# A change to a kernel

A Trainium2 kernel in raw Bass. Each change is traced through the code before it is run; then its result is given, and at the end why.

## The inputs

From the reference program:

~~~python
D_MODEL = 1024
BATCH = 1
SEQ = 256
DEPTH = 1
DEC_BATCH = 1
DEC_SEQ = 512
PAST_LEN = 128
MIX_WIDTH = D_MODEL
HG_HEADS = 4
HG_KEY_DIM = 128
HG_VAL_DIM = (MIX_WIDTH // 2) // HG_HEADS
HG_FWIDTH = HG_HEADS * HG_KEY_DIM
HG_WIDTH = HG_HEADS * HG_VAL_DIM
HG_CHUNK = 64
DA_HEADS = 4
DA_QK_DIM = 64
DA_VAL_DIM = 2 * DA_QK_DIM
DA_QK_WIDTH = DA_HEADS * 2 * DA_QK_DIM
DA_WIDTH = DA_HEADS * DA_VAL_DIM
ROT_DIM = DA_QK_DIM // 4
ROPE_THETA = 500000.0
Q_BLOCK = 128
N_EXPERTS = 16
CAPACITY_FACTOR = 2
D_FF = 2816
NORM_EPS = 1e-6
IN_WIDTHS = (HG_FWIDTH, HG_FWIDTH, HG_FWIDTH, HG_WIDTH, HG_WIDTH, DA_QK_WIDTH, DA_QK_WIDTH, DA_WIDTH)
IN_WIDTH = HG_FWIDTH * 3 + HG_WIDTH * 2 + DA_QK_WIDTH * 2 + DA_WIDTH
kernel_name = "hymba_hgrn2_diffattn_ec_moe_encoder"
_drawn_inputs = setup_inputs
def setup_inputs(seed: int = 0) -> dict:
    key = jax.random.key(seed)
    ks = jax.random.split(key, 20)
    def nrm(k, shape, scale):
        return jax.random.normal(k, shape, jnp.float32) * scale
    def gain(k, shape):
        return 1.0 + 0.02 * jax.random.normal(k, shape, jnp.float32)
    return {
        "x_prompt": nrm(ks[0], (BATCH, SEQ, D_MODEL), 1.0),
        "x_sample": nrm(ks[1], (DEC_BATCH, DEC_SEQ, D_MODEL), 1.0),
        "norm1_w": gain(ks[2], (DEPTH, D_MODEL)),
        "w_in": nrm(ks[3], (DEPTH, D_MODEL, IN_WIDTH), D_MODEL ** -0.5),
        "hg_lb_fwd": nrm(ks[4], (DEPTH + 1, HG_FWIDTH), 0.1),
        "hg_lb_bwd": nrm(ks[5], (DEPTH + 1, HG_FWIDTH), 0.1),
        "hg_norm_w": gain(ks[6], (DEPTH, HG_VAL_DIM)),
        "q_norm_w": gain(ks[7], (DEPTH, DA_QK_DIM)),
        "k_norm_w": gain(ks[8], (DEPTH, DA_QK_DIM)),
        "lambda_q1": nrm(ks[9], (DEPTH, DA_QK_DIM), 0.1),
        "lambda_k1": nrm(ks[10], (DEPTH, DA_QK_DIM), 0.1),
        "lambda_q2": nrm(ks[11], (DEPTH, DA_QK_DIM), 0.1),
        "lambda_k2": nrm(ks[12], (DEPTH, DA_QK_DIM), 0.1),
        "subln_w": gain(ks[13], (DEPTH, DA_VAL_DIM)),
        "w_out": nrm(ks[14], (DEPTH, MIX_WIDTH, D_MODEL), MIX_WIDTH ** -0.5),
        "norm2_w": gain(ks[15], (DEPTH, D_MODEL)),
        "router_w": nrm(ks[16], (DEPTH, D_MODEL, N_EXPERTS), D_MODEL ** -0.5),
        "w1": nrm(ks[17], (DEPTH, N_EXPERTS, D_MODEL, D_FF), D_MODEL ** -0.5),
        "w3": nrm(ks[18], (DEPTH, N_EXPERTS, D_MODEL, D_FF), D_MODEL ** -0.5),
        "w2": nrm(ks[19], (DEPTH, N_EXPERTS, D_FF, D_MODEL), D_FF ** -0.5),
    }
def setup_inputs(seed=0):
    import zlib
    import numpy as np
    out = dict(_drawn_inputs(seed))
    spreads = {}
    factors = {'hg_lb_fwd': 8.0,
     'hg_lb_bwd': 8.0,
     'hg_norm_w': 4.407,
     'q_norm_w': 3.783,
     'k_norm_w': 4.399,
     'lambda_q1': 5.688,
     'lambda_k1': 8.0,
     'subln_w': 3.867,
     'norm2_w': 4.108,
     'lambda_q2': 7.163,
     'lambda_k2': 8.0}
    for name, (base, spread) in spreads.items():
        noise = np.random.default_rng([zlib.crc32(name.encode()), seed]).standard_normal(out[name].shape)
        drawn = base * np.exp(spread * noise) if base else spread * noise
        out[name] = __import__('jax').numpy.asarray(drawn.astype(out[name].dtype))
    for name, factor in factors.items():
        out[name] = (out[name] * factor).astype(out[name].dtype)
    return out
~~~

## The kernel

This version passes the check below. Parts that the changes do not touch are left out, as marked.

~~~python
from contextlib import ExitStack
import numpy as np
import concourse.bass as bass
from concourse import mybir
F32 = mybir.dt.float32
F32R = mybir.dt.float32r
U32 = mybir.dt.uint32
U8 = mybir.dt.uint8
ALU = mybir.AluOpType
ACT = mybir.ActivationFunctionType
AX = mybir.AxisListType
P = 128
D = 1024
KT = D // P
PROMPT, SAMPLE = 256, 512
T = PROMPT + SAMPLE
TILES = T // P
PROMPT_TILES = PROMPT // P
HEADS = 4
HW = HEADS * P
EPS = 1e-6
QK_DIM = 64
LAM_INIT = 0.2
HC = 256
PIECES = 8 * HW // HC
FM_PIECES = 3 * HW // HC
ORDER = [2, 3, 4, 5, 0, 1]
SAMPLE_TILES = 4
FIRST_TILE = [2, 2, 2, 2, 0, 0]
KEY_TILES = [4, 4, 4, 4, 2, 2]
FM_UNITS = 3 * HEADS
TM_UNITS = (PIECES - FM_PIECES) * TILES
COLUMNS = [0, 1, 2, 3, 4, 5, 10, 11, 12, 13, 6, 7, 8, 9, 14, 15]
QK_UNITS = 4 * TILES
QK_HALVES = QK_UNITS // 3
QK_BUFS = 3
HG_PIECES = (6, 7)
LEVELS = [64, 32, 16, 8, 4, 2, 1]
NL = len(LEVELS)
STEPS = 1 + NL
GROUP = 2
PREPS = [(step, g * GROUP + i) for g in range(HEADS // GROUP) for step in range(STEPS + 1) for i in range(GROUP)]
LUS = [u for u in PREPS if u[0] < STEPS]
KEY_BUFS = 3
SPARSE = 8
PREP_AT = [3 * (i + 1) for i in range(SPARSE)] + [26 + i * 34 // 28 for i in range(len(PREPS) - SPARSE)]
LU_AT = [PREP_AT[PREPS.index(u)] for u in LUS]
PRODUCTS = {2: 0, 4: 384, 8: 576, 16: 672, 32: 720, 64: 744}
STAGES = 4
STATE_UNITS = [(0, 0), (1, 1), (0, 2), (1, 5), (0, 3), (1, 4), (0, 4), (1, 3)]
ATT_UNITS = TILES * HEADS
GLA_AT = 2
OUT_AT = 12
# ... lines 54 to 61 stand in the diff
FT = FF // P
CAP_P, CAP_S = 2 * PROMPT // EXPERTS, 2 * SAMPLE // EXPERTS
CAPS = [CAP_S, CAP_P]
WIDTHS = [SAMPLE, PROMPT]
SAMPLE_ROUNDS = CAP_S // 8
ROUNDS_DURING = 4
SLOTS = CAP_P + CAP_S
BLOCK_W = [1024, 1024, 768]
BLOCK_AT = [0, 1024, 2048]
BLOCK_KT = [[3, 3, 2], [3, 3, 2], [4, 4]]
NB = len(BLOCK_W)
UP = [(b, m, sum(BLOCK_KT[b][:i]), n) for b in range(NB) for m in range(2) for i, n in enumerate(BLOCK_KT[b])]
W2_KT = [3, 2, 3, 3, 3, 2, 3, 3]
W2_AT = [sum(W2_KT[:j]) for j in range(len(W2_KT))]
CHUNKS = len(UP) + len(W2_KT)
FIRST = {(b, m): min(c for c, u in enumerate(UP) if u[:2] == (b, m)) for b in range(NB) for m in range(2)}
LAST = {(b, m): max(c for c, u in enumerate(UP) if u[:2] == (b, m)) for b in range(NB) for m in range(2)}
RING = 6
SPLIT = 3
EARLY = 2
CHUNK = 3 * D
HALVES = [[(BLOCK_AT[b] // P + g * BLOCK_W[b] // (2 * P), BLOCK_W[b] // (2 * P)) for g in range(2)] for b in range(NB)]
HID_AT = {LAST[b, 1] + 2 + g: (b, g) for b in range(NB) for g in range(2)}
XE_AT = {len(UP) + 3: 0, len(UP) + 4: 1}
T_PER_EXPERT = 2 * NB + 2
def build(nc, x, norm1, w_in, lbf, lbb, hgw, qw, kw, lams, subw, w_out, norm2, rw, w1, w3, w2,
          ident_d, masks_d, cos_d, sin_d, out, tm_d, qk_d, xt_d):
    perm = ExitStack()
    def sb(stack, name, shape, dt=F32, side="left"):
        return stack.enter_context(nc.sbuf_tensor(name, shape, dt, side=side))
    def sem(name):
        return perm.enter_context(nc.semaphore(name))
    ident = sb(perm, "ident", [P, P])
    norm_w = sb(perm, "head_norm_w", [P, 2, P])
    qk_w = sb(perm, "qk_norm_w", [P, 2, QK_DIM])
    cos = sb(perm, "cos", [P, TILES, 8])
    sin = sb(perm, "sin", [P, TILES, 8])
    lam4 = sb(perm, "lambda_rows", [P, 4, QK_DIM])
    lam_p = sb(perm, "lambda_products", [P, 2, QK_DIM])
    lam_s = sb(perm, "lambda_sums", [P, 2])
    neg_lam = sb(perm, "neg_lambda", [P, 1])
    lb_raw = sb(perm, "lb_raw", [P, 2, 2, HEADS])
    lb_max = sb(perm, "lb_max", [P, 2, HEADS])
    lb = sb(perm, "lb", [P, 2, HEADS])
    one_minus_lb = sb(perm, "one_minus_lb", [P, 2, HEADS])
    token = sb(perm, "token", [SLOTS, EXPERTS], U32)
# ... lines 108 to 117 left out
    exp_sum = sb(perm, "exp_sum", [P, ATT_UNITS, 2])
    exp_r = sb(perm, "exp_r", [P, ATT_UNITS, 2])
    eps_sq = sb(perm, "eps_squares", [P, TILES, HEADS])
    chunk_decay = sb(perm, "chunk_decay", [P, HEADS, 2, TILES])
    left0, right = ExitStack(), ExitStack()
    raw_w = sb(left0, "raw_w", [P, KT, HC])
    qk_raw = [sb(left0, f"qk_raw{i}", [P, 3, HC]) for i in range(QK_BUFS)]
    stage = [sb(left0, f"stage{i}", [P, HC]) for i in range(STAGES)]
    sq = [sb(left0, f"sq{i}", [P, HC]) for i in range(2)]
    first = ExitStack()
    x_in = sb(first, "x_in", [P, TILES, D])
    x_scaled = sb(first, "x_scaled", [P, TILES, D])
    norm1_bc = sb(first, "norm1_bc", [P, D])
    first.close()
    left0.close()
    mixed_stack = ExitStack()
    mixed = sb(mixed_stack, "mixed", [P, TILES, D])
    gla = ExitStack()
    gate = sb(gla, "gate", [P, HEADS, 2, T])
    keys = sb(gla, "keys", [P, HEADS, 2, T])
    q_fm = sb(gla, "q_fm", [P, HEADS, T])
    att_t = sb(gla, "att_t", [P, HEADS, T])
    lev = ExitStack()
    masks = sb(lev, "masks", [P, NL, P], U8)
    rope_t = sb(lev, "rope_t", [P, 4, 3, 4, 8])
    before = ExitStack()
    q_sig = [sb(before, f"q_sigmoid{i}", [P, T]) for i in range(2)]
    masks_f = sb(before, "masks_f", [P, NL, P])
    before.close()
    products = sb(lev, "products", [P, GROUP, 2, T])
    key_mix = [sb(lev, f"key_mix{i}", [P, T]) for i in range(KEY_BUFS)]
    lev.close()
    states = sb(gla, "states", [P, len(STATE_UNITS), HW])
    gla.close()
    xh = sb(right, "x_high", [P, KT, T], F32R, "right")
    xlo = sb(right, "x_low", [P, KT, T], F32R, "right")
    wh, wl = [None, None], [None, None]
    for i in (1, 0):
        wh[i] = sb(right, f"w_high{i}", [P, KT, HC], F32R, "right")
        wl[i] = sb(right, f"w_low{i}", [P, KT, HC], F32R, "right")
    right.close()
    att = ExitStack()
    v_tm = sb(att, "v_tm", [P, TILES, HW], side="right")
    av = sb(att, "av", [P, TILES, HW], side="right")
    probs = [sb(att, f"probs{i}", [P, 2, 512], side="right") for i in range(PROBS)]
# ... lines 163 to 172 stand in the diff
    wol = sb(outp, "wo_low", [P, KT, D], F32R)
# ... lines 174 to 185 stand in the diff
    lmax = sb(outp, "logit_max", [P, TILES])
    lexp = sb(outp, "logit_exp", [P, TILES, EXPERTS])
    lsum = sb(outp, "logit_sum", [P, TILES])
    aff = sb(outp, "affinity", [P, TILES, EXPERTS])
    aff_t = [[sb(outp, f"affinity_t{g}{i}", [EXPERTS, WIDTHS[g]]) for i in range(2)] for g in range(2)]
    top = [sb(outp, f"top_values{g}", [EXPERTS, CAPS[g]]) for g in range(2)]
    top_i = [sb(outp, f"top_tokens{g}", [EXPERTS, CAPS[g]], U32) for g in range(2)]
    slot_gate = sb(outp, "slot_gate", [EXPERTS, SLOTS])
    slot_token = [sb(outp, f"slot_token{g}", [EXPERTS, (CAP_S, SLOTS)[g]]) for g in range(2)]
    outp.close()
    mixed_stack.close()
    moe = ExitStack()
    ring = [sb(moe, f"ring{i}", [P, CHUNK], side="right") for i in range(RING)]
    hid = sb(moe, "hid", [SLOTS, FF])
    hid_h = sb(moe, "hid_high", [P, FT, SLOTS], F32R)
    hid_l = sb(moe, "hid_low", [P, FT, SLOTS], F32R)
    xe = sb(moe, "xe", [SLOTS, D])
    xeh = sb(moe, "xe_high", [P, KT, SLOTS], F32R)
    xel = sb(moe, "xe_low", [P, KT, SLOTS], F32R)
    y_sb = sb(moe, "y_rows", [SLOTS, D])
    ch = [sb(moe, f"chunk_high{i}", [P, CHUNK], F32R) for i in (2, 0, 1)]
    ch = ch[1:] + ch[:1]
    cl = [sb(moe, f"chunk_low{i}", [P, CHUNK], F32R) for i in range(SPLIT)]
    pair = [perm.enter_context(nc.psum_tensor(f"pair{i}", [P, 1024], F32)) for i in range(4)]
    PA, PB, PC, PD = pair
    ident_in = sem("ident_in")
    norm1_in = sem("norm1_in")
    consts_in = sem("consts_in")
    lb_in = sem("lb_in")
    masks_in = sem("masks_in")
    masks_done = sem("masks_done")
    norm2_in = sem("norm2_in")
    x_tile_in = [sem(f"x_tile_in{i}") for i in range(TILES)]
    w_in_sem = [sem(f"w_piece_in{i}") for i in range(2)]
    table_in = sem("table_input")
    x_mean = sem("x_mean_squares")
    setup_v = sem("setup_v")
    setup_a = sem("setup_a")
    x_sq = sem("x_sq")
    x_std = sem("x_std")
    x_rstd = sem("x_rstd")
    xs_ready = sem("xs_ready")
    x_t = sem("x_t")
    xh_done = sem("xh_done")
    xl_done = sem("xl_done")
    wh_done = sem("w_high_done")
    wl_done = sem("w_low_done")
    fm_mm = sem("fm_mm")
    fm_act = sem("fm_act")
    q_done = sem("q_done")
    f_done = sem("f_done")
    k_done = sem("k_done")
    tm_mm = sem("tm_mm")
    tm_ev = sem("tm_ev")
    stage_full = sem("stage_full")
    stage_out = [sem(f"stage_out{i}") for i in range(STAGES)]
    sq_full = sem("sq_full")
    sq_used = sem("sq_used")
    prep_done = sem("level_prepared")
    prod_done = sem("block_products")
    key_mixed = sem("keys_mixed")
# ... lines 247 to 257 stand in the diff
    qk_t = sem("qk_transposed")
    qk_ev = sem("qk_evacuated")
    kd_t = sem("kdec_transposed")
    kd_ev = sem("kdec_evacuated")
    u_mm = sem("update_mm")
    s_done = sem("state_done")
    sc_mm = sem("scores_mm")
    mx_done = sem("score_max")
    ex_done = sem("score_exp")
    pd_v = sem("probs_v")
    pd_rdy = sem("probs_ready")
    pt_mm = sem("probs_transposed")
    pt_ev = sem("probs_t_evacuated")
    pv_mm = sem("pv_mm")
    ao_ev = sem("attention_out")
    go_mm = sem("gla_mm")
    go_ev = sem("gla_out")
    o_sq = sem("out_squares")
    o_red = sem("out_squares_used")
    g_sq = sem("gla_squares")
    g_red = sem("gla_squares_used")
    o_std = sem("out_std")
    o_v = sem("out_v")
    o_eps = sem("out_eps_squares")
    wo_in = [sem(f"wo_in{i}") for i in range(2)]
    woh_done = sem("wo_high_done")
    wol_done = sem("wo_low_done")
    xa_in = [sem(f"x_again_in{i}") for i in range(2)]
    hg_in = [sem(f"hg_in{i}") for i in range(2)]
    mix_v = sem("mix_v")
    mix_rdy = sem("mix_ready")
    mt_mm = sem("mix_transposed")
    mth_done = sem("mix_high_done")
    mtl_done = sem("mix_low_done")
    wo_mm = sem("wo_mm")
    h_done = sem("h_done")
    h_sq = sem("h_squares")
    h_out = [sem(f"h_out{t}") for t in range(TILES)]
    h_mean = sem("h_mean_squares")
    h_std = sem("h_std")
    h_rstd = sem("h_rstd")
    rw_done = sem("router_w_scaled")
    xt_done = sem("xt_done")
    xt_out = sem("xt_out")
    ht_mm = sem("h_transposed")
    ht_a = sem("h_t_first_half_evacuated")
# ... lines 304 to 311 left out
    slots_v = sem("slots_filled")
    slots_t = sem("slots_transposed")
    route_done = sem("route_done")
    raw_in = [sem(f"chunk_in{i}") for i in range(RING)]
    ch_done = sem("chunk_high_done")
    cl_done = sem("chunk_low_done")
    early_low = sem("early_chunk_low_done")
    used = sem("chunks_used")
    silu_done = sem("silu_done")
    hid_done = sem("hid_done")
    t_mm = sem("t_mm")
    th_done = sem("t_high_done")
    tl_done = sem("t_low_done")
    xe_in = sem("xe_in")
    y_ev = sem("y_evacuated")
    y_out = sem("y_scattered")
    y_free = sem("y_rows_free")
    NCONST = 7
    def tile(t):
        return slice(t * P, (t + 1) * P)
    def mixes_to(i):
        return sum(1 for step, _ in LUS[:i + 1] if step > 0)
    def products_to(i):
        step, h = PREPS[i]
        return sum(1 for s, _ in PREPS[:PREPS.index((step - 1, h)) + 1] if 1 <= s < STEPS)
    def across(buf, h, m, t=None):
        at = buf[:, h, 0, :]
        t0, n = (0, T) if t is None else (t * P, P)
        return bass.AP(at.tensor, at.offset + t0, [list(at.ap[0]), [2 * m, n // (2 * m)], [T + m, 2], [1, m]])
    def split_slot_free(hc):
        old = hc - 2
        return (fm_mm, 2 * old + 2) if old < FM_PIECES else (tm_mm, TILES * (old - FM_PIECES + 1))
    def scores_of(a):
        return pair[a % 2]
    KDEC, GLA = PC[:, 0:512], PC[:, 512:1024]
    PV, PT = PD[:, 0:512], PD[:, 512:1024]
    LOGITS = PC[:, 512:512 + EXPERTS]
    def mix_bank():
        return PC[:, :].rearrange("p (k n) -> p k n", k=KT)
    def h_bank(half):
        return PD[:, half * 512:(half + 1) * 512].rearrange("p (k n) -> p k n", k=4)
    def chunk_view(buf, c):
        k, n = (UP[c][3], BLOCK_W[UP[c][0]]) if c < len(UP) else (W2_KT[c - len(UP)], D)
        return buf[:, 0:k * n].rearrange("p (k n) -> p k n", k=k)
    def chunk_size(c):
        return UP[c][3] * BLOCK_W[UP[c][0]] if c < len(UP) else W2_KT[c - len(UP)] * D
# ... lines 358 to 366 stand in the diff
            src = (w1, w3)[m].rearrange("e d n -> (e d) n")[bass.ds(e * D + (ahead * D + k0 * P), n * P),
                                                            BLOCK_AT[b]:BLOCK_AT[b] + BLOCK_W[b]]
        else:
            j = c - len(UP)
            src = w2.rearrange("e f n -> (e f) n")[bass.ds(e * FF + (ahead * FF + W2_AT[j] * P), W2_KT[j] * P), :]
        src = src.rearrange("(k p) n -> p k n", p=P)
        sp.dma_start(chunk_view(ring[c % RING], c), src).then_inc(raw_in[c % RING], 16)
    block = perm.enter_context(nc.Block())
    @block.sync
    def _(sp):
        with nc.allow_non_contiguous_dma(reason="small constants in a transposed layout"):
            for i, t in enumerate(ORDER):
                sp.dma_start(x_in[:, t, :], x[tile(t), :]).then_inc(x_tile_in[t], 16)
                if i == 1:
                    sp.dma_start(ident[:, :], ident_d).then_inc(ident_in, 16)
                    sp.dma_start(norm1_bc[:, :], norm1.partition_broadcast(P)).then_inc(norm1_in, 16)
            load_piece(sp, 0)
            for i, w in enumerate((hgw, subw)):
                sp.dma_start(norm_w[:, i, :], w.partition_broadcast(P)).then_inc(consts_in, 16)
            for i, w in enumerate((qw, kw)):
                sp.dma_start(qk_w[:, i, :], w.partition_broadcast(P)).then_inc(consts_in, 16)
            sp.dma_start(cos[:, :, :], cos_d).then_inc(consts_in, 16)
            sp.dma_start(sin[:, :, :], sin_d).then_inc(consts_in, 16)
            sp.dma_start(lam4[:, :, :], lams.partition_broadcast(P)).then_inc(consts_in, 16)
            for i, d_lb in enumerate((lbf, lbb)):
                for r in range(2):
                    sp.dma_start(lb_raw[:, i, r, :], d_lb[r, :].rearrange("(h k) -> k h", k=P)).then_inc(lb_in, 16)
            sp.wait_ge(x_t, TILES)
            sp.dma_start(masks_f[:, :, :], masks_d).then_inc(masks_in, 16)
            for hc in range(FM_PIECES + 1):
                sp.wait_ge(wl_done, hc + 1)
                load_piece(sp, hc + 1)
            for n in range(TM_UNITS + 9):
                if n < TM_UNITS and n % TILES == 1 and FM_PIECES + 2 + n // TILES < PIECES:
                    sp.wait_ge(wl_done, FM_PIECES + 2 + n // TILES)
                    load_piece(sp, FM_PIECES + 2 + n // TILES)
                if n == TM_UNITS - TILES + 1:
# ... lines 404 to 411 stand in the diff
                    sp.wait_ge(stage_full, m + 1)
                    sp.dma_start(tm_d[tile(n % TILES), c0:c0 + HC], stage[m % STAGES][:, :]).then_inc(stage_out[m % STAGES], 16)
                if n >= 8 and (n - 8) % 3 == 0 and (n - 8) // 3 < QK_HALVES:
                    q = (n - 8) // 3
                    piece, half = divmod(q, 2)
                    rows = qk_d[bass.ds((piece // 2 * HEADS + piece % 2 * 2) * P, 2 * P), half * 3 * P:(half + 1) * 3 * P]
                    sp.wait_ge(qk_ev, q + 1)
                    sp.dma_start(rows.rearrange("(j p) n -> p j n", p=P),
# ... lines 420 to 431 stand in the diff
            for k in range(2):
                sp.dma_start(hg[k][:, :], tm_d[tile(ORDER[k]), HW:2 * HW]).then_inc(hg_in[k], 16)
                sp.dma_start(x_again[k][:, :], x[tile(ORDER[k]), :]).then_inc(xa_in[k], 16)
            for k in range(2, KT):
                sp.wait_ge(wol_done, k - 1)
                sp.dma_start(wo_raw[k % 2][:, :], w_out[tile(k), :]).then_inc(wo_in[k % 2], 16)
            sp.wait_ge(o_red, TILES)
            sp.dma_start(norm2_bc[:, :], norm2.partition_broadcast(P)).then_inc(norm2_in, 16)
            sp.dma_start(rw_sb[:, :, :], rw.rearrange("(k p) e -> p k e", p=P)).then_inc(norm2_in, 16)
            with nc.allow_non_contiguous_dma(reason="one vector in a transposed layout"):
                sp.dma_start(norm2_t[:, :], norm2.rearrange("(k p) -> p k", p=P)).then_inc(norm2_in, 16)
            for t in range(TILES):
                if t >= 1:
                    load_chunk(sp, 0, t - 1)
                if t + 2 < TILES:
                    sp.wait_ge(mix_rdy, t + 1)
                    sp.dma_start(hg[t % 2][:, :], tm_d[tile(ORDER[t + 2]), HW:2 * HW]).then_inc(hg_in[t % 2], 16)
                sp.wait_ge(h_done, t + 1)
                sp.dma_start(out[tile(ORDER[t]), :], mixed[:, t, :]).then_inc(h_out[t], 16)
                if t + 2 < TILES:
                    sp.dma_start(x_again[t % 2][:, :], x[tile(ORDER[t + 2]), :]).then_inc(xa_in[t % 2], 16)
                if t >= 1:
                    sp.wait_ge(xt_done, t)
                    sp.dma_start(xt_d[tile(ORDER[t - 1]), :], mixed[:, t - 1, :]).then_inc(xt_out, 16)
            sp.wait_ge(xt_done, TILES)
            sp.dma_start(xt_d[tile(ORDER[TILES - 1]), :], mixed[:, TILES - 1, :]).then_inc(xt_out, 16)
            for c in range(EARLY):
                sp.wait_ge(early_low, c + 1)
                load_chunk(sp, 0, c + RING)
            sp.wait_ge(route_done, 3)
            load_chunk(sp, 0, RING - 1)
            with sp.Fori(0, EXPERTS - 1) as e:
                for c in range(EARLY, CHUNKS + EARLY):
                    sp.wait_ge(cl_done, e * CHUNKS + (c + 1))
                    load_chunk(sp, e, (c + RING) % CHUNKS, (c + RING) // CHUNKS)
            for c in range(EARLY, CHUNKS - RING):
                sp.wait_ge(cl_done, (EXPERTS - 1) * CHUNKS + c + 1)
                load_chunk(sp, EXPERTS - 1, c + RING)
    @block.tensor
    def _(pe):
        def split_mm(dst, a_high, a_low, b_high, b_low, first, last):
            pe.matmul(dst, a_high, b_high, start=first, stop=False)
            pe.matmul(dst, a_high, b_low, start=False, stop=False)
            return pe.matmul(dst, a_low, b_high, start=False, stop=last)
        pe.wait_ge(ident_in, 16)
        for i, t in enumerate(ORDER):
# ... lines 478 to 480 left out
            for k in range(KT):
                mm = pe.transpose(pair[2 + i % 2][:, tile(k)], x_scaled[:, t, tile(k)], ident[:, :])
            mm.then_inc(x_t, 1)
        for u in range(FM_UNITS):
# ... lines 485 to 492 left out
            dst = pair[u % 2]
            cols = slice((u % 2) * P, (u % 2 + 1) * P)
            for d0, d1, x0, x1, tiles in ((0, SAMPLE, PROMPT, T, SAMPLE_TILES), (512, 512 + PROMPT, 0, PROMPT, TILES)):
                if u == 0:
                    pe.wait_ge(xl_done, tiles)
                for k in range(KT):
                    mm = split_mm(dst[:, d0:d1], wh[hc % 2][:, k, cols], wl[hc % 2][:, k, cols],
                                  xh[:, k, x0:x1], xlo[:, k, x0:x1], k == 0, k == KT - 1)
            mm.then_inc(fm_mm, 1)
        def token_major(n):
# ... lines 503 to 507 left out
            dst = PC[:, (n % 2) * 512:(n % 2) * 512 + HC]
            for k in range(KT):
                mm = split_mm(dst, xh[:, k, tile(t)], xlo[:, k, tile(t)], wh[hc % 2][:, k, :],
                              wl[hc % 2][:, k, :], k == 0, k == KT - 1)
            mm.then_inc(tm_mm, 1)
        def pairs_of_level(i):
            step, h = LUS[i]
            m = 1 << max(step - 1, 0)
            dst = pair[i % 2]
# ... lines 517 to 525 left out
            for t in range(TILES):
                at = dst[:, t // 3 * 512 + t % 3 * P:t // 3 * 512 + t % 3 * P + P]
                query = q_fm[:, h, tile(t)] if step <= 1 else across(gate, h, m, t)
                mm = pe.matmul(at, key_mix[i % KEY_BUFS][:, tile(t)], query, start=True, stop=True)
            mm.then_inc(lu_mm, 1)
        def transpose_qk(q):
# ... lines 532 to 534 left out
            for j in range(2):
                for i in range(3):
                    mm = pe.transpose(PD[:, tile(3 * j + i)], qk_raw[q % QK_BUFS][:, i, tile(j)], ident[:, :])
            mm.then_inc(qk_t, 1)
        for n in range(TM_UNITS + 2):
            if n < TM_UNITS:
                token_major(n)
            if n - 1 in LU_AT:
                pairs_of_level(LU_AT.index(n - 1))
            if n >= 6 and n % 3 == 0 and (n - 6) // 3 < QK_HALVES:
                transpose_qk((n - 6) // 3)
        def transpose_kdec(w):
            d, t = STATE_UNITS[w]
            if w == 0:
                pe.wait_ge(prep_done, len(PREPS))
                pe.wait_ge(tm_ev, TM_UNITS)
            else:
                pe.wait_ge(kd_ev, w)
            for h in range(HEADS):
                mm = pe.transpose(KDEC[:, tile(h)], keys[:, h, d, tile(t)], ident[:, :])
            mm.then_inc(kd_t, 1)
        def updates(w):
            d, t = STATE_UNITS[w]
            pe.wait_ge(kd_ev, w + 1)
            if w == 0:
                pe.wait_ge(v_in, 16)
            else:
                pe.wait_ge(s_done, w)
            for h in range(HEADS):
                mm = pe.matmul(GLA[:, tile(h)], kdec_tm[w % KDEC_BUFS][:, tile(h)], v_tm[:, t, tile(h)], start=True, stop=True)
            mm.then_inc(u_mm, 1)
        def hgrn_out(i):
            t = ORDER[i]
            if i >= 1:
                pe.wait_ge(go_ev, i)
            else:
                pe.wait_ge(s_done, len(STATE_UNITS))
                pe.wait_ge(lu_ev, len(LUS))
            for h in range(HEADS):
                terms = [(att_t[:, h, tile(t)], v_tm[:, t, tile(h)])]
                if (0, t - 1) in STATE_UNITS:
                    terms.append((gate[:, h, 1, tile(t)], states[:, STATE_UNITS.index((0, t - 1)), tile(h)]))
                if (1, t + 1) in STATE_UNITS:
                    terms.append((gate[:, h, 0, tile(t)], states[:, STATE_UNITS.index((1, t + 1)), tile(h)]))
                for j, (a, b) in enumerate(terms):
                    mm = pe.matmul(GLA[:, tile(h)], a, b, start=j == 0, stop=j == len(terms) - 1)
            mm.then_inc(go_mm, 1)
# ... lines 582 to 598 stand in the diff
            if a == 0:
                pe.wait_ge(qk_ev, QK_HALVES)
            else:
                pe.wait_ge(pt_ev, a)
            for k in range(KEY_TILES[a // HEADS]):
                mm = pe.transpose(PT[:, tile(k)], probs[a % PROBS][:, 0, tile(k)], ident[:, :])
            mm.then_inc(pt_mm, 1)
        def values(a):
# ... lines 607 to 613 stand in the diff
                mm = pe.matmul(PV[:, tile(h)], probs_t[a % 2][:, tile(k)],
                               av[:, FIRST_TILE[i] + k, tile(h)], start=k == 0, stop=k == KEY_TILES[i] - 1)
            mm.then_inc(pv_mm, 1)
        for a in range(ATT_UNITS + 3):
            if a < ATT_UNITS:
                scores(a)
            if 0 <= a - GLA_AT < len(STATE_UNITS):
                transpose_kdec(a - GLA_AT)
            if 2 <= a < ATT_UNITS + 2:
                transpose_probs(a - 2)
            if 0 <= a - GLA_AT - 1 < len(STATE_UNITS):
                updates(a - GLA_AT - 1)
            if 0 <= a - OUT_AT < TILES:
                hgrn_out(a - OUT_AT)
            if a >= 3:
                values(a - 3)
        def transpose_mix(t):
            pe.wait_ge(mix_rdy, t + 1)
            if t == 0:
                pe.wait_ge(go_ev, TILES)
            else:
                pe.wait_ge(mtl_done, t)
            if t >= 3:
                pe.wait_ge(lg_ev, t - 2)
            for k in range(KT):
                mm = pe.transpose(PC[:, tile(k)], mixed[:, t, tile(k)], ident[:, :])
            mm.then_inc(mt_mm, 1)
        def transpose_h(t):
            pe.wait_ge(h_done, t + 1)
            if t == 0:
                pe.wait_ge(pt_ev, ATT_UNITS)
                pe.wait_ge(ao_ev, TILES)
            else:
                pe.wait_ge(ht_a, t)
                pe.wait_ge(ht_v, t)
            for k in range(KT):
                mm = pe.transpose(PD[:, tile(k)], mixed[:, t, tile(k)], ident[:, :])
            mm.then_inc(ht_mm, 1)
        def logits(t):
            pe.wait_ge(ht_a, t + 1)
            pe.wait_ge(ht_v, t + 1)
            pe.wait_ge(mtl_done, min(t + 3, TILES))
            if t == 0:
                pe.wait_ge(rw_done, 1)
            else:
                pe.wait_ge(lg_ev, t)
            for k in range(KT):
                mm = pe.matmul(LOGITS, xtt[t % 2][:, k, :], rw_sb[:, k, :], start=k == 0, stop=k == KT - 1)
            mm.then_inc(lg_mm, 1)
        def transpose_affinity(g):
            t0, t1 = GROUPS[g]
# ... lines 665 to 669 left out
            for t in range(t0, t1):
                mm = pe.transpose(PC[0:EXPERTS, tile(t - t0)], aff[:, t, :], ident[:, :])
            mm.then_inc(rt_t, 1)
        transpose_mix(0)
        transpose_mix(1)
        for t in range(TILES):
# ... lines 676 to 682 left out
            for k in range(KT):
# ... lines 684 to 689 left out
                if t == SAMPLE_TILES and k == KT - 1:
                    transpose_affinity(0)
                for half in range(2):
                    cols = slice(half * 512, (half + 1) * 512)
                    mm = split_mm(pair[t % 2][:, cols], mth[t % 2][:, k, :], mtl[t % 2][:, k, :],
                                  woh[:, k, cols], wol[:, k, cols], k == 0, k == KT - 1)
            mm.then_inc(wo_mm, 1)
# ... lines 697 to 706 left out
        TB = (PC[:, 0:512], PC[:, 512:1024])
        def transpose_rows(j, value):
            if j == 0:
                pe.wait_ge(xe_in, value)
            for k in range(4):
                mm = pe.transpose(TB[j][:, k * SLOTS:(k + 1) * SLOTS], xe[:, tile(4 * j + k)],
                                  ident[0:SLOTS, 0:SLOTS])
            mm.then_inc(t_mm, 1)
# ... lines 715 to 717 left out
        def expert(e, last):
            for c in range(CHUNKS):
                pe.wait_ge(cl_done, e * CHUNKS + (c + 1))
                hi, lo = chunk_view(ch[c % SPLIT], c), chunk_view(cl[c % SPLIT], c)
                if c < len(UP):
                    b, m, k0, n = UP[c]
# ... lines 724 to 729 left out
                    for k in range(n):
                        for c0 in range(0, BLOCK_W[b], 512):
                            cols = slice(c0, min(c0 + 512, BLOCK_W[b]))
                            mm = split_mm((PA, PB)[m][0:SLOTS, cols], xeh[:, k0 + k, :], xel[:, k0 + k, :],
                                          hi[:, k, cols], lo[:, k, cols], k0 + k == 0, k0 + k == KT - 1)
                else:
# ... lines 736 to 743 left out
                    for k in range(W2_KT[j]):
                        kk = W2_AT[j] + k
                        for half in range(2):
                            cols = slice(half * 512, (half + 1) * 512)
                            mm = split_mm(PD[0:SLOTS, cols], hid_h[:, kk, :], hid_l[:, kk, :],
                                          hi[:, k, cols], lo[:, k, cols], kk == 0, kk == FT - 1)
                mm.then_inc(used, 1)
                if c in HID_AT:
                    b, g = HID_AT[c]
                    k0, n = HALVES[b][g]
                    pe.wait_ge(hid_done, e * NB + (b + 2))
                    pe.wait_ge(tl_done, e * T_PER_EXPERT + (1 + 2 * b + g))
                    for i in range(n):
                        mm = pe.transpose(TB[g][:, i * SLOTS:(i + 1) * SLOTS], hid[:, tile(k0 + i)],
                                          ident[0:SLOTS, 0:SLOTS])
                    mm.then_inc(t_mm, 1)
# ... lines 760 to 766 left out
    def _(act):
# ... lines 768 to 772 left out
        def squares(i):
            t = ORDER[i]
# ... lines 775 to 779 left out
        def x_high(i):
            act.wait_ge(x_t, i + 1)
            act.activation(xh[:, :, tile(ORDER[i])], pair[2 + i % 2][:, :].rearrange("p (k n) -> p k n", k=KT),
# ... lines 783 to 798 left out
        for u in range(FM_UNITS):
# ... lines 800 to 802 left out
            if u < HEADS:
                if u >= 2:
                    act.wait_ge(q_done, u - 1)
                dst = q_sig[u % 2][:, :]
            else:
                dst = gate[:, u % HEADS, 2 - u // HEADS, :]
            if u == 0:
                act.wait_ge(x_t, TILES)
            act.activation(dst[:, PROMPT:T], pair[u % 2][:, 0:SAMPLE], ACT.Sigmoid)
            act.activation(dst[:, 0:PROMPT], pair[u % 2][:, 512:512 + PROMPT], ACT.Sigmoid).then_inc(fm_act, 1)
# ... lines 813 to 863 left out
        def evac_kdec(w):
            act.wait_ge(kd_t, w + 1)
            if w >= KDEC_BUFS:
                act.wait_ge(u_mm, w - KDEC_BUFS + 1)
            act.activation(kdec_tm[w % KDEC_BUFS][:, :], KDEC, ACT.Copy).then_inc(kd_ev, 1)
# ... lines 869 to 883 left out
        def exponentials(a):
# ... lines 885 to 888 left out
            for c in range(2):
                ins = act.activation(probs[a % PROBS][:, c, 0:n], scores_of(a)[:, c * 512:c * 512 + n], ACT.Exp,
# ... lines 891 to 898 left out
        def w_out_high(k):
            act.wait_ge(wo_in[k % 2], 16 * (k // 2 + 1))
            act.activation(woh[:, k, :], wo_raw[k % 2][:, :], ACT.Copy).then_inc(woh_done, 1)
# ... lines 902 to 941 left out
        def router_exp(g):
            t0, t1 = GROUPS[g]
            act.wait_ge(rt_v, 7 * g + 3)
            act.activation(lexp[:, t0:t1, :], logit[:, t0:t1, :], ACT.Exp).then_inc(rt_exp, 1)
        mix_high(0)
        mix_high(1)
        for t in range(TILES):
# ... lines 949 to 954 left out
            if t == SAMPLE_TILES - 1:
                router_exp(0)
        router_exp(1)
        TB = (PC[:, 0:512], PC[:, 512:1024])
# ... lines 959 to 967 left out
        def expert(e, last):
            for cc in range(2, CHUNKS + 2):
# ... lines 970 to 977 left out
                if c in HID_AT:
                    b, g = HID_AT[c]
                    k0, n = HALVES[b][g]
                    act.wait_ge(t_mm, e * T_PER_EXPERT + (3 + 2 * b + g))
                    act.activation(hid_h[:, k0:k0 + n, :], TB[g][:, 0:n * SLOTS].rearrange("p (k n) -> p k n", k=n),
# ... lines 983 to 1003 left out
    def _(dve):
# ... lines 1005 to 1008 left out
        def mean_and_rstd(g):
            two = slice(2 * g, 2 * g + 2)
            dve.wait_ge(x_sq, 2 * g + 2)
            dve.tensor_scalar(stat1[:, two], stat1[:, two], 1.0 / D, EPS, ALU.mult, ALU.add).then_inc(x_mean, 1)
# ... lines 1013 to 1015 left out
        def scale(i):
            t = ORDER[i]
            dve.scalar_tensor_tensor(out=x_scaled[:, t, :], in0=x_in[:, t, :], scalar=rstd1[:, i:i + 1],
                                     in1=norm1_bc[:, :], op0=ALU.mult, op1=ALU.mult).then_inc(xs_ready, 1)
        def x_low(i):
            dve.wait_ge(xh_done, i + 1)
            dve.tensor_tensor(xlo[:, :, tile(ORDER[i])], pair[2 + i % 2][:, :].rearrange("p (k n) -> p k n", k=KT),
                              xh[:, :, tile(ORDER[i])].bitcast(F32), ALU.subtract).then_inc(xl_done, 1)
# ... lines 1024 to 1066 left out
        for u in range(FM_UNITS):
# ... lines 1068 to 1070 left out
            if u < HEADS:
                for d0, d1, p0 in ((PROMPT, T, 0), (0, PROMPT, 512)):
# ... lines 1073 to 1088 left out
        def block_products(h, d, m):
            v = gate[:, h, d, :] if m == 1 else products[:, h % GROUP, d, PRODUCTS[m]:PRODUCTS[m] + T // m]
            v = v.rearrange("p (b s) -> p b s", s=2)
            return [v[:, :, s:s + 1].to_broadcast([P, T // (2 * m), m]) for s in range(2)]
        def double_products(h, m):
            v = gate[:, h, :, :] if m == 1 else products[:, h % GROUP, :, PRODUCTS[m]:PRODUCTS[m] + T // m]
            v = v.rearrange("p d (b s) -> p d b s", s=2)
            dst = chunk_decay[:, h, :, :] if 2 * m == P else products[:, h % GROUP, :, PRODUCTS[2 * m]:PRODUCTS[2 * m] + T // (2 * m)]
            dve.tensor_tensor(dst, v[:, :, :, 0], v[:, :, :, 1], ALU.mult).then_inc(prod_done, 1)
# ... lines 1098 to 1101 left out
        def widen_queries(h, m):
# ... lines 1103 to 1105 left out
            factor = bass.AP(f.tensor, f.offset + at + 1, [list(f.ap[0]), [2, T // (2 * m)], [T - 1, 2], [0, m]])
            return dve.tensor_tensor(own, own, factor, ALU.mult)
        def prepare(i):
# ... lines 1109 to 1122 left out
            elif step == 2:
# ... lines 1124 to 1129 left out
                ins = dve.tensor_tensor(bass.AP(g.tensor, g.offset, [list(g.ap[0]), [T + 1, 2], [2, T // 2]]),
                                        bass.AP(q.tensor, q.offset, [list(q.ap[0]), [1, 2], [2, T // 2]]),
                                        bass.AP(f.tensor, f.offset + PRODUCTS[2], [list(f.ap[0]), [T, 2], [1, T // 2]]),
# ... lines 1133 to 1140 left out
        def merge(i):
# ... lines 1142 to 1145 left out
            dst = att_t[:, h, :].rearrange("p (g t n) -> p g t n", g=2, n=P)
            src = pair[i % 2][:, :].rearrange("p (g n) -> p g n", g=2)[:, :, 0:384].rearrange("p g (t n) -> p g t n", n=P)
            if step == 0:
                mask = ident[:, :].unsqueeze(1).unsqueeze(1).to_broadcast([P, 2, 3, P])
                ins = dve.tensor_tensor(dst, src, mask, ALU.mult)
            else:
                mask = masks[:, NL - step, :].unsqueeze(1).unsqueeze(1).to_broadcast([P, 2, 3, P])
                ins = dve.copy_predicated(dst, mask, src)
# ... lines 1154 to 1166 left out
        def qk_norm(q):
# ... lines 1168 to 1171 left out
            rows = qk_raw[q % QK_BUFS][:, :, :].rearrange("p t (g n) -> p t g n", n=QK_DIM)
            dve.tensor_tensor(rows, rows, qk_rstd[:, t, g].unsqueeze(3).to_broadcast([P, 3, 4, QK_DIM]), ALU.mult).then_inc(qk_v, 1)
# ... lines 1174 to 1177 left out
            x1, x2 = rows[:, :, :, 0:8], rows[:, :, :, 8:16]
# ... lines 1179 to 1218 left out
        def score_max(a):
            n = KEY_TILES[a // HEADS] * P
            dve.wait_ge(sc_mm, a + 1)
            dve.tensor_reduce(neg_max[:, a, :], scores_of(a)[:, :].rearrange("p (c n) -> p c n", c=2)[:, :, 0:n],
# ... lines 1223 to 1262 left out
        for a in range(ATT_UNITS + 4):
# ... lines 1264 to 1274 left out
            if 0 <= a - WO_AT - 1 < KT:
                k = a - WO_AT - 1
                dve.wait_ge(woh_done, k + 1)
                dve.tensor_tensor(wol[:, k, :], wo_raw[k % 2][:, :], woh[:, k, :].bitcast(F32), ALU.subtract).then_inc(wol_done, 1)
# ... lines 1279 to 1307 left out
        def h_mean_square(t):
            dve.wait_ge(h_sq, t + 1)
            dve.tensor_scalar(stat2[:, t:t + 1], stat2[:, t:t + 1], 1.0 / D, EPS, ALU.mult, ALU.add).then_inc(h_mean, 1)
# ... lines 1311 to 1319 left out
        def router_logits(g):
            t0, t1 = GROUPS[g]
            own = logit[:, t0:t1, :]
            dve.wait_ge(lg_ev, t1)
            dve.tensor_reduce(lmax[:, t0:t1], own, AX.X, ALU.max).then_inc(rt_v, 1)
            dve.wait_ge(rt_v, 7 * g + 1)
            dve.tensor_tensor(own, own, lmax[:, t0:t1].unsqueeze(2).to_broadcast([P, t1 - t0, EXPERTS]),
                              ALU.subtract).then_inc(rt_v, 1)
            dve.wait_ge(rt_v, 7 * g + 2)
            dve.wait_ge(h_rstd, t1)
            dve.tensor_tensor(own, own, rstd2[:, t0:t1].unsqueeze(2).to_broadcast([P, t1 - t0, EXPERTS]),
                              ALU.mult).then_inc(rt_v, 1)
        def router_affinity(g):
            t0, t1 = GROUPS[g]
            dve.wait_ge(rt_exp, g + 1)
            dve.tensor_reduce(lsum[:, t0:t1], lexp[:, t0:t1, :], AX.X, ALU.add).then_inc(rt_v, 1)
            dve.wait_ge(rt_v, 7 * g + 4)
            dve.reciprocal(lsum[:, t0:t1], lsum[:, t0:t1]).then_inc(rt_v, 1)
            dve.wait_ge(rt_v, 7 * g + 5)
            dve.tensor_tensor(aff[:, t0:t1, :], lexp[:, t0:t1, :],
                              lsum[:, t0:t1].unsqueeze(2).to_broadcast([P, t1 - t0, EXPERTS]), ALU.mult).then_inc(rt_ready, 1)
            dve.sem_inc(rt_v, 2)
        def affinity_columns(g):
            dve.wait_ge(rt_t, g + 1)
            dve.tensor_copy(aff_t[g][0][:, :], PC[0:EXPERTS, 0:WIDTHS[g]]).then_inc(top_v[g], 1)
# ... lines 1345 to 1357 left out
        for t in range(SAMPLE_TILES - 1):
# ... lines 1359 to 1366 left out
        t = SAMPLE_TILES - 1
# ... lines 1368 to 1408 left out
        dve.tensor_scalar(slot_token[0][:, :], top_i[0][:, :], float(PROMPT), None, ALU.add).then_inc(slots_v, 1)
# ... lines 1410 to 1414 left out
        TB = (PC[:, 0:512], PC[:, 512:1024])
# ... lines 1416 to 1424 left out
        def expert(e, last):
            for cc in range(2, CHUNKS + 2):
# ... lines 1427 to 1435 left out
                if c in HID_AT:
                    b, g = HID_AT[c]
                    k0, n = HALVES[b][g]
                    dve.wait_ge(th_done, e * T_PER_EXPERT + (3 + 2 * b + g))
                    dve.tensor_tensor(hid_l[:, k0:k0 + n, :], TB[g][:, 0:n * SLOTS].rearrange("p (k n) -> p k n", k=n),
                                      hid_h[:, k0:k0 + n, :].bitcast(F32), ALU.subtract).then_inc(tl_done, 1)
# ... lines 1442 to 1452 left out
    def _(pool):
        def gather(e):
            pool.indirect_dma_start(out=xe[:, :], out_offset=None, in_=xt_d,
                                    in_offset=bass.IndirectOffsetOnAxis(ap=token[:, e:e + 1], axis=0),
                                    bounds_check=T - 1).then_inc(xe_in, 16)
# ... lines 1458 to 1465 left out
        for e in range(EXPERTS):
# ... lines 1467 to 1470 left out
            pool.indirect_dma_start(out=out, out_offset=bass.IndirectOffsetOnAxis(ap=token[:, e:e + 1], axis=0),
                                    in_=y_sb[:, :], in_offset=None, bounds_check=T - 1,
# ... lines 1473 to 1475 left out
    moe.close()
    perm.close()
def constants():
# ... lines 1479 to 1485 left out
    position = np.concatenate([np.arange(PROMPT), np.arange(SAMPLE)]).astype(np.float32)
    angle = (position[:, None] * inv_freq[None, :]).reshape(TILES, P, half).transpose(1, 0, 2)
    return ident, masks, np.ascontiguousarray(np.cos(angle)), np.ascontiguousarray(np.sin(angle))
def kernel(**inputs):
# ... lines 1490 to 1508 left out
    out = nc.dram_tensor("y", (T, D), F32, kind="ExternalOutput").ap()
    tm_d = nc.dram_tensor("projected", (T, 5 * HW), F32).ap()
    qk_d = nc.dram_tensor("queries_and_keys", (2 * HEADS * P, T), F32).ap()
    xt_d = nc.dram_tensor("moe_rows", (T, D), F32).ap()
    build(nc, *aps, out, tm_d, qk_d, xt_d)
    y = run_bass_kernel_spmd(nc, [arrays], core_ids=[0]).results[0]["y"]
    return y[None, :PROMPT], y[None, PROMPT:]
~~~

## The check

Each version is built for the chip and then run in the instruction-level simulator with its race detector on. The run must end, and the outputs must be finite and agree with the reference within bounds. A version can fail by a data race, a semaphore race, a deadlock, NaN or inf, wrong values, a read of memory that it has not written, or a refusal by the build. The simulator fills memory that was never written with NaN and refuses most reads of bytes that still belong to an earlier tile. The race detector takes semaphore waits and drains, with what follows from them, as order. Queue order serves between TensorE's matmuls and transposes, except in the row-tile case below; on another engine it does not order a compute instruction's write after an earlier compute instruction's read, whatever the distance. It also counts as data races, when nothing orders them, two engines on one PSUM bank and 32-partition quadrant, reads included; two matmuls from different row tiles of one tiling mode into one bank and quadrant; and two Pool instructions in which different Q7 cores both read or both write the same 16 partitions, the cores being counted from each operand's start partition. A wait on an engine's compute instruction covers its earlier compute instructions. Most reads of SBUF or PSUM bytes last written under another tensor's name are refused, padding included.

## Change 1, to the kernel above

~~~diff
--- before.py
+++ after.py
@@ -54,8 +54,7 @@
 WO_AT = OUT_AT + TILES + 1
 NORM_AT = ATT_UNITS
 PROBS = 3
-KDEC_BUFS = 4
-EARLY_HEADS = 2
+KDEC_BUFS = 6
 EXPERTS = 16
 GROUPS = [(0, SAMPLE_TILES), (SAMPLE_TILES, TILES)]
 FF = 2816
@@ -163,10 +162,8 @@
     probs_t = [sb(att, f"probs_t{i}", [P, 512], side="right") for i in range(2)]
     kdec_tm = [sb(att, f"kdec_tm{i}", [P, HW], side="right") for i in range(KDEC_BUFS)]
     sq_o = sb(att, "sq_o", [P, D], side="right")
-    qt, kt_ = [None] * HEADS, [None] * HEADS
-    for h in (2, 3, 0, 1):
-        qt[h] = sb(att, f"q_t{h}", [P, T], side="right")
-        kt_[h] = sb(att, f"k_t{h}", [P, T], side="right")
+    qt = [[sb(att, f"q_t{g}{h}", [P, WIDTHS[g]], side="right") for h in range(HEADS)] for g in (1, 0)][::-1]
+    kt_ = [[sb(att, f"k_t{g}{h}", [P, WIDTHS[g]], side="right") for h in range(HEADS)] for g in (1, 0)][::-1]
     att.close()
     outp = ExitStack()
     woh = sb(outp, "wo_high", [P, KT, D], F32R)
@@ -174,12 +171,12 @@
     hg = [sb(outp, f"hg{i}", [P, HW]) for i in range(2)]
     x_again = [sb(outp, f"x_again{i}", [P, D]) for i in range(2)]
     mth = [sb(outp, f"mix_high{i}", [P, KT, P], F32R) for i in range(2)]
+    raw_out = ExitStack()
+    wo_raw = [sb(raw_out, f"wo_raw{i}", [P, D]) for i in range(2)]
+    raw_out.close()
     mtl = [sb(outp, f"mix_low{i}", [P, KT, P], F32R) for i in range(2)]
     norm2_t = sb(outp, "norm2_t", [P, KT])
     rw_sb = sb(outp, "router_w", [P, KT, EXPERTS])
-    raw_out = ExitStack()
-    wo_raw = [sb(raw_out, f"wo_raw{i}", [P, D]) for i in range(2)]
-    raw_out.close()
     xtt = [sb(outp, f"h_t{i}", [P, KT, P]) for i in range(2)]
     norm2_bc = sb(outp, "norm2_bc", [P, D])
     logit = sb(outp, "logit", [P, TILES, EXPERTS])
@@ -247,11 +244,11 @@
     lu_mm = sem("level_mm")
     lu_ev = sem("level_merged")
     v_in = sem("v_in")
-    av_in = sem("av_in")
+    av_in = [sem(f"av_in{g}") for g in range(2)]
     qk_full = sem("qk_unit_copied")
     qk_ms = sem("qk_mean_squares")
     qk_out = [sem(f"qk_out{i}") for i in range(QK_BUFS)]
-    qkt_in = [sem(f"qkt_in{h}") for h in range(HEADS)]
+    qkt_in = [sem(f"qkt_in{g}") for g in range(2)]
     qk_std = sem("qk_std")
     qk_v = sem("qk_v")
     qk_rdy = sem("qk_ready")
@@ -358,9 +355,14 @@
     def load_piece(sp, hc):
         c0 = COLUMNS[hc] * HC
         sp.dma_start(raw_w[:, :, :], w_in[:, c0:c0 + HC].rearrange("(k p) n -> p k n", p=P)).then_inc(w_in_sem[hc % 2], 16)
-    def load_head(sp, h):
-        sp.dma_start(kt_[h][:, :], qk_d[(HEADS + h) * P:(HEADS + h + 1) * P, :]).then_inc(qkt_in[h], 16)
-        sp.dma_start(qt[h][:, :], qk_d[h * P:(h + 1) * P, :]).then_inc(qkt_in[h], 16)
+    def load_heads(sp, g):
+        c0 = (PROMPT, 0)[g]
+        for h in range(HEADS):
+            for dst, row in ((kt_[g][h], HEADS + h), (qt[g][h], h)):
+                sp.dma_start(dst[:, :], qk_d[row * P:(row + 1) * P, c0:c0 + WIDTHS[g]]).then_inc(qkt_in[g], 16)
+    def load_values(sp, g):
+        t0, t1 = ((2, TILES), (0, 2))[g]
+        sp.dma_start(av[:, t0:t1, :], tm_d[t0 * P:t1 * P, 4 * HW:5 * HW].rearrange("(t p) n -> p t n", p=P)).then_inc(av_in[g], 16)
     def load_chunk(sp, e, c, ahead=0):
         if c < len(UP):
             b, m, k0, n = UP[c]
@@ -404,8 +406,7 @@
                     sp.wait_ge(tm_mm, TM_UNITS - TILES)
                     for i in range(QK_BUFS):
                         sp.wait_ge(qk_out[i], 16 * len(range(i, QK_HALVES, QK_BUFS)))
-                    for h in range(EARLY_HEADS):
-                        load_head(sp, h)
+                    load_heads(sp, 0)
                 if QK_UNITS <= n < TM_UNITS:
                     m = n - QK_UNITS
                     c0 = (COLUMNS[FM_PIECES + n // TILES] - FM_PIECES) * HC
@@ -420,12 +421,12 @@
                                  qk_raw[q % QK_BUFS][:, :, :].rearrange("p t n -> p (t n)").rearrange("p (j n) -> p j n", j=2)
                                  ).then_inc(qk_out[q % QK_BUFS], 16)
             sp.wait_ge(tm_mm, TM_UNITS)
+            sp.dma_start(v_tm[:, :, :], tm_d[:, 0:HW].rearrange("(t p) n -> p t n", p=P)).then_inc(v_in, 16)
             for i in range(STAGES):
                 sp.wait_ge(stage_out[i], 16 * ((TM_UNITS - QK_UNITS) // STAGES))
-            sp.dma_start(v_tm[:, :, :], tm_d[:, 0:HW].rearrange("(t p) n -> p t n", p=P)).then_inc(v_in, 16)
-            for h in range(EARLY_HEADS, HEADS):
-                load_head(sp, h)
-            sp.dma_start(av[:, :, :], tm_d[:, 4 * HW:5 * HW].rearrange("(t p) n -> p t n", p=P)).then_inc(av_in, 16)
+            load_values(sp, 0)
+            load_heads(sp, 1)
+            load_values(sp, 1)
             sp.wait_ge(go_mm, TILES)
             for k in range(2):
                 sp.dma_start(wo_raw[k % 2][:, :], w_out[tile(k), :]).then_inc(wo_in[k % 2], 16)
@@ -582,17 +583,17 @@
         def scores(a):
             i, h = divmod(a, HEADS)
             n = KEY_TILES[i] * P
-            k0 = FIRST_TILE[i] * P
+            g = 0 if i < SAMPLE_TILES else 1
             if a < 2:
                 pe.wait_ge(lu_ev, len(LUS))
             else:
                 pe.wait_ge(ex_done, a - 1)
-            if a < HEADS:
-                pe.wait_ge(qkt_in[h], 32)
+            if i == GROUPS[g][0]:
+                pe.wait_ge(qkt_in[g], 32 * (h + 1))
             for c in range(2):
                 rows = slice(c * QK_DIM, (c + 1) * QK_DIM)
-                mm = pe.matmul(scores_of(a)[:, c * 512:c * 512 + n], qt[h][rows, tile(ORDER[i])],
-                               kt_[h][rows, k0:k0 + n], start=True, stop=True)
+                mm = pe.matmul(scores_of(a)[:, c * 512:c * 512 + n], qt[g][h][rows, tile(ORDER[i] - FIRST_TILE[i])],
+                               kt_[g][h][rows, 0:n], start=True, stop=True)
             mm.then_inc(sc_mm, 1)
         def transpose_probs(a):
             pe.wait_ge(pd_rdy, a + 1)
@@ -607,7 +608,9 @@
             i, h = divmod(a, HEADS)
             pe.wait_ge(pt_ev, a + 1)
             if a == 0:
-                pe.wait_ge(av_in, 16)
+                pe.wait_ge(av_in[0], 16)
+            if a == SAMPLE_TILES * HEADS:
+                pe.wait_ge(av_in[1], 16)
             if h == 0 and i >= 1:
                 pe.wait_ge(ao_ev, i)
             for k in range(KEY_TILES[i]):
~~~

### Trace

Step 1, the hunks in order.
- Constants: `KDEC_BUFS` goes from 4 to 6 and `EARLY_HEADS` is removed.
- Right-side `att` tensors: per-head `q_t`/`k_t` of 768 columns become `qt[g][h]`, `kt_[g][h]` of width 512 (g=0) or 256 (g=1), allocated g=1 first.
- `wo_raw` moves between `mth` and `mtl`.
- Semaphores: `av_in` becomes two; `qkt_in` goes from one per head to one per group.
- `load_head` becomes `load_heads(sp, g)` (8 DMAs on `qkt_in[g]`) and `load_values(sp, g)`.
- SP at `n == TM_UNITS - TILES + 1` loads all of group 0 instead of heads 0 and 1.
- SP after `tm_mm >= TM_UNITS`: the `v_tm` load moves ahead of the `stage_out` waits; then values 0, heads 1, values 1.
- `scores` waits `qkt_in[g] >= 32 * (h + 1)` and indexes group-relative.
- `values` waits `av_in[0]` at a=0 and `av_in[1]` at a=16.

Step 2, right-side space, in bytes per partition from the right edge. The earlier occupants: `x_high` 8·768·4 = 24576, at 0–24576. `x_low` is at 24576–49152. The weights come in order `for i in (1, 0)`: `w_high1` 49152–57344, `w_low1` 57344–65536, `w_high0` 65536–73728, `w_low0` 73728–81920.

The new `att`: `v_tm` 0–12288, `av` to 24576, `probs` (3·4096) to 36864, `probs_t` to 40960, six `kdec_tm` to 53248, `sq_o` to 57344. Then `qt` for g=1, four of 1024, at 57344–61440. `qt` for g=0, four of 2048, is at 61440–69632. `kt_` g=1 is 69632–73728 and `kt_` g=0 is 73728–81920. The sum is 81920, exactly what the weights occupied, so space does not grow past the old peak.

Step 3. Question: which of those bytes are still live when group 0 is loaded early? `qt[0][0]` is at 61440–63488 and `qt[0][1]` at 63488–65536; both lie inside `w_low1` (57344–65536). `qt[0][2]` and `qt[0][3]` lie in `w_high0`, and `kt_[0]` in `w_low0`. Measuring from either end of the region, the same tensors stand on the same weights, since both stacks are on the right side.

For comparison, the old layout had `kdec_tm` to 49152, `sq_o` to 53248, heads 2 and 3 at 53248–65536, and heads 0 and 1 from 65536. The two early heads therefore stood only on buffer 0's weights.

Step 4, who still reads `w_low1`. TM_UNITS = (16−6)·6 = 60. The early load is at n = 60−6+1 = 55, after `sp.wait_ge(tm_mm, TM_UNITS - TILES)`, a wait for 54. Units 0–53 use pieces 6–14; units 54–59 belong to piece 6+9 = 15. The line giving `hc` in `token_major` is left out, but `load_piece(sp, FM_PIECES + 2 + n // TILES)` and the stage address `COLUMNS[FM_PIECES + n // TILES]` fix six units per piece. Piece 15 is odd, so the matmuls read `wh[1]` and `wl[1]`:
`mm = split_mm(dst, xh..., xlo..., wh[hc % 2][:, k, :], wl[hc % 2][:, k, :], ...)`.

At n=54 SP has also waited `stage_full >= 31`, which covers unit 54 at best. Nothing in the printed SP waits covers units 55–59: the `qk_out` waits concern the eight transposed halves, the last issued at n = 29. The wait on all of `TM_UNITS` stands only after the loop.

So `load_heads(sp, 0)` issues, as its second DMA, `qt[0][0]` into `w_low1`, and as its fourth `qt[0][1]`, while PE goes on reading that half of `wl[1]` for five more token-major units. No semaphore orders the DMA write against those reads. This is a data race: half of the low weight of the last piece (four of its eight k slices) is overwritten by query data. Any later unit that reads after the write also reads bytes carrying another tensor's name, and its low-order term would be wrong.

Step 5, the shared semaphore. `load_heads` issues 8 DMAs back to back, each `then_inc(qkt_in[g], 16)`. `scores(0)` waits 32, `scores(1)` 64, `scores(2)` 96, and `scores(3)` 128. The DMA page of the Trainium skill says completion is not FIFO per issuing engine and that partial increments of DMAs in flight on one semaphore can fill a count together. Hence 32 can be met without the first pair having landed. This is a semaphore race at the waits of 32 and 64; 128 is sound. It is the same for g=1 at a=16..19. The old code waited 32 on a semaphore with exactly two DMAs.

Step 6, `v_tm` ahead of the `stage_out` waits. Columns 0:512 of `tm_d` come from pieces 10 and 11 of the order (`COLUMNS` 6 and 7), stage units m = 0..11. SP has waited `stage_full` through m=35. Stage buffers number four, so filling m=15 needs the stage DMA of m=11 to be done, if the filling engine waits on `stage_out`; that line is left out. The verdict does not rest on it.

Step 7, `wo_raw`. In `outp`: `woh` 0–32768, `wol` to 65536, `hg` to 69632, `x_again` to 77824, `mth` to 86016, `wo_raw` 86016–94208. `states` runs 73728–90112 in `gla`, so `wo_raw[0]` now stands on the last two state units. Its first load follows `sp.wait_ge(go_mm, TILES)`, which covers all PE reads of `states`. `mtl` now reuses `wo_raw`'s bytes; its writer is DVE, after the `wol` loop on DVE in the printed order, and the exact lines are left out.

Step 8, `kdec_tm` 4 and 5 at 49152–53248 stand on `w_high1`. ACT writes them after `kd_t`, which PE raises after all token-major work, so they are ordered.

Step 9, indices. For i=0..3, `ORDER[i] - FIRST_TILE[i]` is 0..3, in width 512; for i=4,5 it is 0,1 in width 256. Keys `0:n` are 512 or 256. `load_values(0)` covers tiles 2–5 and `load_values(1)` tiles 0–1, matching `FIRST_TILE`. All shapes agree, and group 1's region is loaded only after `tm_mm` reaches 60.

Step 10, weighing. Two faults stand: the early query load over `w_low1` while units 55–59 read it, and the partial-count waits on `qkt_in`. The first is met earlier, before any `scores` runs, and is unordered on every schedule. A refused read of foreign bytes would be its consequence, but PE is already inside the unit that reads `wl[1]` when the write comes, so the unordered write is the likelier first report. The forecast is failure by a data race in SBUF between the SP load of `qt[0][0]`/`qt[0][1]` and the PE reads of `wl[1]`.

Verdict before the run: it fails with a data race (chance of passing: 3 in 100).

### Result

The version failed with a data race.

~~~text
RaceCondition: Single-core race (core 0)
WRITE(q_t00) without proper synchronization with prior op READ(w_low1) which is PE instruction #2180, but this WRITE is only synchronized with PE instructions through #2166. The current op is SDMA packets on HWDGE queue of SP (qSPDynamicHW) engines 0,1,2,3,4,5,6,7,8,9,10,11,12,13,14,15 (#76 on engine 0).
Prior Instruction I-2888 :  PE Matmult out=[dt.float32@pair2_set+512:[[1024, 128], [1, 256]]] in=[dt.float32r@w_low1_set+512:[[2048, 128], [1, 256]], dt.float32r@x_high_set+1664:[[6144, 128], [1, 128]]] start_tensor_calc=False stop_tensor_calc=False tile_size=(128, 128) tile_position=(0, 0) 
Current Instruction I-187 :  SP DMACopy out=[dt.float32@q_t00_set:[[512, 128], [1, 512]]] in=[dt.float32@queries_and_keys_set+256:[[768, 128], [1, 512]]] queue=qSPDynamicHW mode=Copy oob_is_err=True cce_op=AluOpType.bypass single_packet=False ant_dge_precooked=True  update:S[qkt_in0]+=16
~~~

## Trying a fix

Step 4 found this fault: `q_t00` is written over `w_low1` with PE known only through #2166, before read #2180. Both arrays of group 0 must stand on `w_high0` and `w_low0`. Step 5's partial counts on `qkt_in` need the full count too.

~~~diff
--- before.py
+++ after.py
@@ -163,6 +163,8 @@
     kdec_tm = [sb(att, f"kdec_tm{i}", [P, HW], side="right") for i in range(KDEC_BUFS)]
     sq_o = sb(att, "sq_o", [P, D], side="right")
-    qt = [[sb(att, f"q_t{g}{h}", [P, WIDTHS[g]], side="right") for h in range(HEADS)] for g in (1, 0)][::-1]
-    kt_ = [[sb(att, f"k_t{g}{h}", [P, WIDTHS[g]], side="right") for h in range(HEADS)] for g in (1, 0)][::-1]
+    qt, kt_ = [None, None], [None, None]
+    for g in (1, 0):
+        qt[g] = [sb(att, f"q_t{g}{h}", [P, WIDTHS[g]], side="right") for h in range(HEADS)]
+        kt_[g] = [sb(att, f"k_t{g}{h}", [P, WIDTHS[g]], side="right") for h in range(HEADS)]
     att.close()
     outp = ExitStack()
@@ -590,5 +592,5 @@
                 pe.wait_ge(ex_done, a - 1)
             if i == GROUPS[g][0]:
-                pe.wait_ge(qkt_in[g], 32 * (h + 1))
+                pe.wait_ge(qkt_in[g], 32 * HEADS)
             for c in range(2):
                 rows = slice(c * QK_DIM, (c + 1) * QK_DIM)
~~~

Group 1 now fills 57344 to 65536, loaded after `tm_mm` reaches 60. Group 0 fills 65536 to 81920, exactly buffer 0's weights, last read by unit 53, which the wait for 54 covers. The total stays 81920. Each group's eight DMAs give 128, which every wait now asks for. The remaining risk is the moved `wo_raw` and the earlier `v_tm` load, whose order rests on left-out waits that are likely there, so a pass is expected. Chance of passing: 88 in 100.

The patched version passed the check.

The run confirms that the two edits together pass; neither was run alone, and the patched version was not run on a chip. The patch cures the fault. "must stand" is too strong: loading after `tm_mm` reaches 60 would also order the writes, at the cost of the early load. The first scores of a group now wait for all four heads, and the repeated wait adds nothing. The forecast on `wo_raw` and `v_tm` leans on left-out lines.

## Why change 1 failed

The deciding rule is from the code and the message: a DMA that overwrites memory that another engine's instructions read needs a wait that covers the last reader of those very bytes. Before the change the allocation order `(2, 3, 0, 1)` gave that, since it put the early heads on buffer 0, whose readers the wait for 54 covers. On a chip nothing printed holds the DMA back, so weights could be corrupted (not run).

The trace in hindsight. Right outcome, right cause. Steps 3 and 4 decided it, and both hold: `qt[0][0]` in `w_low1`, and SP's waits leaving units 55–59 uncovered. In step 2, 81920 is what `x_high`, `x_low` and the weights occupied together, not the weights alone.

Step 5's second fault, eight DMAs on one semaphore with waits of 32, 64 and 96, is absent from the patched version. No run shows whether the checker would have reported it; the DMA page of the Trainium skill supports the hazard.

Steps 6 and 7 rested partly on left-out lines (the stage filler's wait, the writer of `mtl`). The patched version keeps the moved `v_tm` load and the new place of `wo_raw` and passes, which settles them for the simulator only.

To carry over. When tensors loaded early are re-laid over a double-buffered region, compute each one's byte interval and check that the wait before its load covers the last reader of that very buffer. When several DMAs on one semaphore can be in flight together, wait for the full sum of all of them; a smaller count is sound only where the later DMAs' increments are ordered after the wait, or after the increments that it counts.
